# A change to a kernel

A Trainium2 kernel in Tile. Each change is traced through the code before it is run; then its result is given, and at the end why.

## The inputs

From the reference program:

~~~python
D_MODEL = 1024
BATCH = 1
SEQ = 1024
DEPTH = 2
CTX_LEN = 256
GRID_W = 64
EPS = 1e-6
N_MOD = 6
N_MIXERS = 4
GROUP_WIDTH = D_MODEL // N_MIXERS
MIX_WIDTH = N_MIXERS * GROUP_WIDTH
SSD_HEAD_DIM = 64
SSD_HEADS = GROUP_WIDTH // SSD_HEAD_DIM
SSD_GROUPS = 2
SSD_STATE = 128
SSD_CONV = 4
SSD_CHUNK = 128
SSD_CONV_CH = GROUP_WIDTH + 2 * SSD_GROUPS * SSD_STATE
SSD_IN = GROUP_WIDTH + SSD_CONV_CH + 2 * SSD_HEADS
LRU_WIDTH = GROUP_WIDTH
LRU_BLOCKS = 4
LRU_BLOCK_W = LRU_WIDTH // LRU_BLOCKS
LRU_CONV = 4
LRU_C = 8.0
LRU_IN = 2 * LRU_WIDTH
ATTN_HEAD_DIM = 64
ATTN_Q_HEADS = GROUP_WIDTH // ATTN_HEAD_DIM
ATTN_KV_HEADS = 2
ATTN_GQA = ATTN_Q_HEADS // ATTN_KV_HEADS
ATTN_IN = (ATTN_Q_HEADS + 2 * ATTN_KV_HEADS) * ATTN_HEAD_DIM
Q_BLOCK = 128
WINDOW = 128
ROPE_THETA = 10000.0
ROPE_AXIS_DIM = ATTN_HEAD_DIM // 2
IN_COLS = SSD_IN + LRU_IN + 2 * ATTN_IN
IN_SPLITS = (SSD_IN, SSD_IN + LRU_IN, SSD_IN + LRU_IN + ATTN_IN)
FFN_HIDDEN = 4 * D_MODEL
F32 = jnp.float32
~~~

The reference program's inputs, by name, type and shape:

~~~text
x: float32 [1, 1024, 1024]
c: float32 [1, 1024]
ctx: float32 [1, 256, 1024]
c_ctx: float32 [1024]
w_mod: float32 [2, 1024, 6144]
b_mod: float32 [2, 6144]
g_mix: float32 [2, 1024]
w_in: float32 [2, 1024, 2568]
ssd_conv_w: float32 [2, 4, 768]
ssd_conv_b: float32 [2, 768]
ssd_a_log: float32 [2, 2, 4]
ssd_dt_bias: float32 [2, 2, 4]
ssd_d: float32 [2, 4]
ssd_norm_g: float32 [2, 256]
lru_conv_w: float32 [2, 4, 256]
lru_conv_b: float32 [2, 256]
lru_lambda: float32 [2, 2, 256]
lru_w_a: float32 [2, 2, 4, 64, 64]
lru_b_a: float32 [2, 2, 256]
lru_w_i: float32 [2, 2, 4, 64, 64]
lru_b_i: float32 [2, 2, 256]
gqa_q_norm: float32 [2, 64]
gqa_k_norm: float32 [2, 64]
swa_q_norm: float32 [2, 64]
swa_k_norm: float32 [2, 64]
swa_sink: float32 [2, 4]
w_out: float32 [2, 1024, 1024]
g_ffn: float32 [2, 1024]
w_ffn1: float32 [2, 1024, 4096]
w_ffn2: float32 [2, 4096, 1024]
~~~

## The kernel

This version passes the check below. Parts that the changes do not touch are left out, as marked.

~~~python
from contextlib import ExitStack
import numpy as np
import concourse.bass as bass
from concourse import mybir
F32 = mybir.dt.float32
F32R = mybir.dt.float32r
AF = mybir.ActivationFunctionType
ALU = mybir.AluOpType
AX = mybir.AxisListType
P = 128
D = 1024
SEQ = 1024
CTX = 256
T = CTX + SEQ
KD = D // P
NT = T // P
DEPTH = 2
FFN = 4096
EPS = 1e-6
WU = 264
G_CTX = (0, 256)
G_LAT = ((256, 512), (768, 512))
G_ALL = (G_CTX,) + G_LAT
C_GMIX, C_GFFN, C_BMOD, C_SCW, C_SCB, C_SD, C_SG = 0, 8, 16, 64, 88, 94, 96
C_LCW, C_LCB, C_LAM, C_LBA, C_LBI, NPP = 98, 106, 108, 112, 116, 120
R_GC, R_GD, R_DTB, R_AL, R_SK, NRW = 0, 192, 384, 392, 400, 404
K_ID, K_ONE, K_LE, K_GE, K_WM, NCST = 0, 128, 256, 384, 512, 896
W_Z, W_X, W_B, W_C, W_DT = 0, 256, 512, 768, 1024
W_LG, W_LX, W_AC, W_AD = 1032, 1288, 1544, 2056
GELU_C = 0.7978845608028654
def f(ap):
    return ap.bitcast(F32)
class Net:
    def __init__(self, tc, ctx, I, out, dbg=None):
        self.tc, self.nc, self.I, self.out, self.dbg = tc, tc.nc, I, out, dbg or {}
        en = ctx.enter_context
        self.cp = en(tc.tile_pool(name="cp", bufs=1))
        self.up = en(tc.tile_pool(name="up", bufs=25))
        self.sp = en(tc.tile_pool(name="sp", bufs=16))
        self.wp = en(tc.tile_pool(name="wp", bufs=3))
        self.tp = en(tc.tile_pool(name="tp", bufs=6))
        self.pp = en(tc.tile_pool(name="pp", bufs=8, space=bass.MemoryType.PSUM))
        self.dp = en(tc.tile_pool(name="dp", bufs=1, space=bass.MemoryType.DRAM))
    def U(self, dt=F32):
        return self.up.tile([P, T], dt, tag="u", name="u")
    def S(self, n=512, dt=F32):
        return self.sp.tile([P, 512], dt, tag="s", name="s")[:, :n]
    def PS(self):
        return self.pp.tile([P, 512], F32, tag="ps", name="ps")
    def tiny(self, n, tag="t"):
        return self.tp.tile([P, 32], F32, tag=tag, name=tag)[:, :n]
    def const(self, shape, name, dt=F32):
        return self.cp.tile(list(shape), dt, tag=name, name=name)
    def copy_a(self, o, i, **k):
        self.nc.scalar.activation(o, i, AF.Copy, **k)
    def act(self, o, i, fn, **k):
        self.nc.scalar.activation(o, i, fn, **k)
    def stt(self, o, a, s, b, op0, op1):
        self.nc.vector.scalar_tensor_tensor(o, a, s, b, op0=op0, op1=op1)
    def mm3(self, o, ah, al, bh, bl, start, stop):
        mm = self.nc.tensor.matmul
        mm(o, ah, bh, start=start, stop=False)
        mm(o, ah, bl, start=False, stop=False)
        mm(o, al, bh, start=False, stop=stop)
    def save(self, name, ap):
        if name in self.dbg:
            self.nc.sync.dma_start(self.dbg[name], ap)
    def setup(self):
        nc = self.nc
        cst = self.const([P, NCST], "cst")
        nc.sync.dma_start(cst, self.I["cst"])
        self.ident = cst[:, K_ID:K_ID + P]
        self.ones = cst[:, K_ONE:K_ONE + P]
        self.le = cst[:, K_LE:K_LE + P]
# ... lines 75 to 88 left out
    def late_setup(self):
        nc = self.nc
        self.cos = self.const([P, 8, 64], "cos")
        nc.sync.dma_start(self.cos, self.I["cos"])
        self.sin = self.const([P, 8, 64], "sin")
        nc.sync.dma_start(self.sin, self.I["sin"])
# ... lines 95 to 97 left out
        pp = self.const([P, NPP], f"pp{l}")
# ... lines 99 to 105 left out
        sp = self.tiny(4)
# ... lines 107 to 113 left out
    def layer_rows(self, l):
        nc = self.nc
        p = self.L[l]
        rw = self.cp.tile([P, NRW], F32, tag="rw", name="rw")
        nc.sync.dma_start(rw, self.I["rw"][l:l + 1, :].to_broadcast([P, NRW]))
        ea = self.cp.tile([P, 8], F32, tag="ea", name="ea")
        self.act(ea, rw[:, R_AL:R_AL + 8], AF.Exp)
        p["rw"], p["ea"] = rw, ea
    def softplus(self, o, x, n):
        nc = self.nc
        tl = [self.tp.tile([P, 80], F32, tag="sf", name="sf", bufs=4)[:, :n] for _ in range(4)]
# ... lines 125 to 132 left out
        for c in (13.0, 11.0, 9.0, 7.0, 5.0, 3.0):
            self.stt(q, q, 1.0 / c, z, ALU.add, ALU.mult)
        self.stt(q, q, 1.0, s, ALU.add, ALU.mult)
        nc.vector.tensor_scalar(e, x, 0.0, None, op0=ALU.max)
        self.stt(o, q, 2.0, e, ALU.mult, ALU.add)
    def wsplit(self, loads, n):
        nc = self.nc
        raw = self.wp.tile([P, 4 * WU], F32, tag="raw", name="raw", bufs=2)[:, :n]
        for dst, src in loads(raw):
            nc.sync.dma_start(dst, src)
        wh = self.wp.tile([P, 4 * WU], F32R, tag="wh", name="wh")[:, :n]
        self.copy_a(wh, raw)
        wl = self.wp.tile([P, 4 * WU], F32R, tag="wl", name="wl")[:, :n]
        nc.gpsimd.tensor_sub(wl, raw, f(wh))
        return wh, wl
    def wcols(self, w, c0):
        return self.wsplit(lambda r: [(r.rearrange("p (k c) -> p k c", k=KD),
                                       w[:, c0:c0 + P].rearrange("(k p) c -> p k c", p=P))], 1024)
    def wrows(self, w, r0):
        return self.wsplit(lambda r: [(r, w[r0:r0 + P, :])], 1024)
    def mod_bank(self, l, b):
        nc = self.nc
        ps = self.PS()
        for k in range(KD):
            for hf in range(2):
                raw = self.wp.tile([P, 4 * WU], F32, tag="raw", name="raw", bufs=2)[:, :1024]
                c0 = 2048 * b + 1024 * hf
                nc.sync.dma_start(raw, self.I["w_mod"][l, k * P:(k + 1) * P, c0:c0 + 1024])
                for q in range(2):
                    cg = 2 * hf + q
                    nc.tensor.matmul(ps[32 * cg:32 * cg + 32, :], self.csil[:, k, :], raw[:, 512 * q:512 * q + 512],
                                     start=k == 0, stop=k == KD - 1, skip_group_check=True,
                                     tile_position=(0, 32 * cg))
        sb = self.S()
        self.copy_a(sb, ps)
        pt = self.PS()
        for q in range(4):
            nc.tensor.transpose(pt[:, q * P:(q + 1) * P], sb[:, q * P:(q + 1) * P], self.ident)
        m = self.L[l]["mods"]
        v = pt.rearrange("p (q c j) -> p c q j", q=4, c=4)[:, :, :, 0:2]
        bm = self.L[l]["pp"][:, C_BMOD + 16 * b:C_BMOD + 16 * b + 16].rearrange("p (c q) -> p c q", c=4)
        for st in range(2):
            nc.vector.tensor_add(m[:, 16 * b:16 * b + 16, st].rearrange("p (c q) -> p c q", c=4), v[:, :, :, st], bm)
    def mods(self, l, banks):
        nc = self.nc
        p = self.L[l]
        if "mods" not in p:
            p["mods"] = self.const([P, 48, 2], f"mods{l}")
            p["s"] = [self.const([P, 8, 2], f"ms{l}{i}") for i in range(2)]
        for b in banks:
            self.mod_bank(l, b)
            if b != 1:
                i, j, cg = (0, 1, C_GMIX) if b == 0 else (1, 4, C_GFFN)
                for st in range(2):
                    self.stt(p["s"][i][:, :, st], p["mods"][:, 8 * j:8 * j + 8, st], 1.0, p["pp"][:, cg:cg + 8],
                             ALU.add, ALU.mult)
    def load_x(self):
# ... lines 190 to 193 left out
        for t in range(NT):
            raw = self.wp.tile([P, 4 * WU], F32, tag="raw", name="raw", bufs=2)[:, :D]
            nc.sync.dma_start(raw, srcs[t])
            for hf in range(2):
                ps = self.PS()
                for q in range(4):
                    k = 4 * hf + q
# ... lines 201 to 208 left out
    def spill_x(self, xT):
        xd = []
        for k in range(KD):
            d = self.dp.tile([P, T], F32, tag=f"xd{self.nd}_{k}", name=f"xd{self.nd}_{k}")
            self.nc.sync.dma_start(d, xT[k])
            xd.append(d)
        self.nd += 1
        return xd
    nd = 0
    def unspill_x(self, xd, need_ctx):
        xT = []
        for k in range(KD):
            x = self.U()
            self.nc.sync.dma_start(x, xd[k])
            xT.append(x)
        return xT
    def norm(self, l, i, xT, groups):
        nc = self.nc
        p = self.L[l]
        hh = [self.U(F32R) for _ in range(KD)]
        hl = [self.U(F32R) for _ in range(KD)]
        for (t0, n) in groups:
            t = slice(t0, t0 + n)
            st = 1 if t0 < CTX else 0
            acc = self.S(n)
            for k in range(KD):
                if k == 0:
                    self.act(acc, xT[k][:, t], AF.Square)
                else:
                    sq = self.S(n)
                    self.act(sq, xT[k][:, t], AF.Square)
                    nc.vector.tensor_add(acc, acc, sq)
            nt = n // P
            pss = self.PS()
            for j in range(nt):
                nc.tensor.matmul(pss[:, j:j + 1], acc[:, j * P:(j + 1) * P], self.ones[:, 0:1], start=True, stop=True)
            ms = self.tiny(nt)
            nc.vector.tensor_scalar(ms, pss[:, :nt], 1.0 / D, EPS, op0=ALU.mult, op1=ALU.add)
            rs = self.tiny(nt)
            nc.gpsimd.tensor_tensor(rs, ms, self.mhalf.to_broadcast([P, nt]), op=ALU.pow)
            rb = self.PS()
            for j in range(nt):
                nc.tensor.transpose(rb[:, j * P:(j + 1) * P], rs[:, j:j + 1].to_broadcast([P, P]), self.ident)
            for k in range(KD):
                a = self.S(n)
                nc.vector.tensor_mul(a, xT[k][:, t], rb[:, :n])
                sc, sh = p["s"][i][:, k, st:st + 1], p["mods"][:, 24 * i + k, st:st + 1]
                nc.scalar.activation(hh[k][:, t], a, AF.Identity, scale=sc, bias=sh)
                nc.vector.tensor_scalar(a, a, sc, sh, op0=ALU.mult, op1=ALU.add)
                nc.gpsimd.tensor_sub(hl[k][:, t], a, f(hh[k][:, t]))
        return hh, hl
    def proj(self, w, h, groups, evac):
        hh, hl = h
        wh, wl = w
        for (t0, n) in groups:
            t = slice(t0, t0 + n)
            ps = self.PS()
            for k in range(KD):
                c = slice(k * P, k * P + P)
                self.mm3(ps[:, :n], wh[:, c], wl[:, c], hh[k][:, t], hl[k][:, t], k == 0, k == KD - 1)
            evac(ps[:, :n], t0, n)
    def conv(self, src, w, b, groups_lat_only=False):
        nc = self.nc
        o = self.U()
        segs = ((CTX, SEQ),) if groups_lat_only else ((0, CTX), (CTX, SEQ))
        for (t0, n) in segs:
            self.act(o[:, t0:t0 + n], src[:, t0:t0 + n], AF.Identity, scale=w[:, 2:3], bias=b)
            for k, s in ((0, -2), (1, -1), (3, 1)):
                a, e = t0 + max(0, -s), t0 + n - max(0, s)
                self.stt(o[:, a:e], src[:, a + s:e + s], w[:, k:k + 1], o[:, a:e], ALU.mult, ALU.add)
        return o
    def pcol(self, l, h, c0, groups):
        o = self.U()
        def ev(ps, t0, n):
            self.copy_a(o[:, t0:t0 + n], ps)
        self.proj(self.wcols(self.I["w_in"][l], c0), h, groups, ev)
        return o
    def unit_proj(self, l, h, base, kv, rope_r, with_dt):
# ... lines 287 to 292 left out
            def loads(r, kh=kh):
                r = r.rearrange("p (k c) -> p k c", k=4)
                def src(c0, n):
                    return w[512 * kh:512 * kh + 512, c0:c0 + n].rearrange("(k p) c -> p k c", p=P)
                ls = [(r[:, :, 0:128], src(base + 128 * kv, 128)),
                      (r[:, :, 128:192], src(base + 256 + 64 * kv, 64)),
                      (r[:, :, 192:256], src(base + 384 + 64 * kv, 64))]
                if with_dt:
                    ls.append((r[:, :, 256:264], src(W_DT, 8)))
                return ls
# ... lines 303 to 306 left out
        V = self.U(F32R).rearrange("p (c d) -> p c d", d=P)
        if with_dt:
            self.dtr = self.tp.tile([P, NT, 8], F32, tag="dtr", name="dtr", bufs=1)
        g = self.L[l]["rw"][:, rope_r:rope_r + 192]
        for tp in range(NT // 2):
# ... lines 312 to 344 left out
            nc.vector.tensor_mul(n1.rearrange("p (a g d) -> p a g d", a=2, d=64),
                                 qk.rearrange("p a (g d) -> p a g d", d=64),
                                 rs.rearrange("p (a g) -> p a g", a=2)[:, :, :, None].to_broadcast([P, 2, 3, 64]))
            n1v = n1.rearrange("p (a c) -> p a c", a=2)
            nc.gpsimd.tensor_mul(n1v, n1v, g[:, None, :].to_broadcast([P, 2, 192]))
            if tp > 0:
                ct = self.cos[:, 2 * tp - 2:2 * tp, :]
# ... lines 352 to 354 left out
                nc.vector.tensor_mul(n2.rearrange("p (a g d) -> p a g d", a=2, d=64), n14,
                                     ct[:, :, None, :].to_broadcast([P, 2, 3, 64]))
                n3 = self.S(384)
                for a in range(2):
# ... lines 359 to 361 left out
                    for hf in range(2):
                        nc.gpsimd.tensor_mul(y4[:, :, :, hf], x4[:, :, :, 1 - hf],
                                             s4[:, None, :, hf].to_broadcast([P, 3, 2, 16]))
                nc.vector.tensor_add(n2, n2, n3)
            else:
# ... lines 367 to 369 left out
            for a in range(2):
                s4, x3 = st[a], n2v[:, a].rearrange("p (g d) -> p g d", d=64)
                self.copy_a(s4[:, 0:2, 0].bitcast(F32R), x3[:, 0:2])
                self.copy_a(s4[:, 2, :, :].bitcast(F32R), x3[:, 2:3].to_broadcast([P, 2, 64]))
                nc.vector.tensor_sub(s4[:, 0:2, 1], x3[:, 0:2], s4[:, 0:2, 0])
                nc.vector.tensor_sub(s4[:, 3, :, :], x3[:, 2:3].to_broadcast([P, 2, 64]), s4[:, 2, :, :])
            for half in range(2):
                pt = self.PS()
                for gi in range(2):
                    for a in range(2):
                        nc.tensor.transpose(pt[:, gi * 256 + a * P:gi * 256 + a * P + P],
                                            st[a][:, 2 * half + gi].rearrange("p s d -> p (s d)"), self.ident)
                tk = slice(2 * tp * P, 2 * tp * P + 256)
                dst = qT if half == 0 else [kH, kL]
                self.copy_a(dst[0][:, tk], pt[:, 0:256])
                nc.vector.tensor_copy(dst[1][:, tk], pt[:, 256:512])
        return qT, kH, kL, V
    def attn_tile(self, unit, qt, banks, sink, mix):
        nc = self.nc
        qT, kH, kL, V = unit
        tq = slice(qt * P, qt * P + P)
        nb = len(banks)
        pr = []
        for hd in range(2):
            mx = self.tiny(nb + 1)
            src = []
            for b, (k0, n, mask) in enumerate(banks):
                ps = self.PS()[:, :n]
                ks = slice(k0, k0 + n)
                nc.tensor.matmul(ps, qT[hd][:, tq], kH[:, ks], start=True, stop=False)
                nc.tensor.matmul(ps, qT[hd][:, tq], kL[:, ks], start=False, stop=True)
                if mask is not None:
                    sb = self.S(n)
                    nc.vector.tensor_add(sb, ps, mask)
                    ps = sb
                nc.vector.reduce_max(mx[:, b:b + 1], ps, axis=AX.X)
                src.append(ps)
            nm = self.tiny(1)
            if sink is not None:
                nc.vector.tensor_copy(mx[:, nb:nb + 1], sink[:, hd:hd + 1])
                nc.vector.tensor_reduce(nm, mx, axis=AX.X, op=ALU.max, negate=True)
            else:
                nc.vector.tensor_reduce(nm, mx[:, :nb], axis=AX.X, op=ALU.max, negate=True)
            sm = self.tiny(nb + 1)
            pb = []
            for b, (k0, n, mask) in enumerate(banks):
                pe = self.S(n)
                self.act(pe, src[b], AF.Exp, bias=nm, accum_out=sm[:, b:b + 1])
                pb.append(pe)
            ns = nb
            if sink is not None:
                self.act(sm[:, nb:nb + 1], sink[:, hd:hd + 1], AF.Exp, bias=nm)
                ns = nb + 1
            sv = self.tiny(1)
            nc.vector.reduce_sum(sv, sm[:, :ns], axis=AX.X)
            nc.vector.reciprocal(sv, sv)
            for b, (k0, n, mask) in enumerate(banks):
                nc.gpsimd.tensor_scalar(pb[b], pb[b], sv, None, op0=ALU.mult)
            pr.append(pb)
        kcs = [(b, j, (k0 // P) + j) for b, (k0, n, _) in enumerate(banks) for j in range(n // P)]
        po = self.PS()
        for i in range(0, len(kcs), 2):
            two = kcs[i:i + 2]
            w = 256 * len(two)
            pt = self.PS()
            for e, (b, j, kc) in enumerate(two):
                for hd in range(2):
                    nc.tensor.transpose(pt[:, e * 256 + hd * P:e * 256 + hd * P + P], pr[hd][b][:, j * P:j * P + P],
                                        self.ident)
            th, tl = self.S(w, F32R), self.S(w, F32R)
            self.copy_a(th, pt[:, :w])
            nc.vector.tensor_sub(tl, pt[:, :w], f(th))
            for e, (b, j, kc) in enumerate(two):
                c = slice(e * 256, e * 256 + 256)
                nc.tensor.matmul(po[:, :256], V[:, kc, :], th[:, c], start=i + e == 0, stop=False)
                nc.tensor.matmul(po[:, :256], V[:, kc, :], tl[:, c], start=False, stop=i + e == len(kcs) - 1)
        lo = self.S(256)
        self.copy_a(lo[0:64], po[64:128, :256])
        for hd in range(2):
            nc.vector.tensor_add(mix[64 * hd:64 * hd + 64, tq], po[0:64, hd * P:hd * P + P], lo[0:64, hd * P:hd * P + P])
    def attention(self, l, unit, kind, kv, need_ctx):
        mix = self.U()
        sk = self.L[l]["rw"][:, R_SK + 2 * kv:R_SK + 2 * kv + 2]
        if need_ctx:
            for qt in range(2):
                self.attn_tile(unit, qt, [(0, 256, None)], sk if kind == "D" else None, mix)
        for qb in range(8):
            if kind == "C":
                banks, s = [(0, 512, None), (512, 512, None), (1024, 256, None)], None
            else:
                lo, hi = max(qb - 1, 0), min(qb + 2, 8)
                m0 = (lo - (qb - 1)) * P
                banks = [(CTX + lo * P, (hi - lo) * P, self.wmask[:, m0:m0 + (hi - lo) * P]), (0, 256, None)]
                s = sk
            self.attn_tile(unit, 2 + qb, banks, s, mix)
        return mix
    def ssd_dt(self, l):
        nc = self.nc
        p = self.L[l]
        c = {}
        def small(n):
            return self.tp.tile([P, NT, 2, 4], F32, tag=n, name=n, bufs=1)
        dt = small("dt")
        fl = "p c d h -> p (c d h)"
        self.softplus(dt.rearrange(fl), self.dtr.rearrange("p c d -> p (c d)"), 80)
        dA = small("dA")
        nc.vector.tensor_scalar(dA, dt, -1.0, None, op0=ALU.mult)
        nc.vector.tensor_mul(dA.rearrange("p c d h -> p c (d h)"), dA.rearrange("p c d h -> p c (d h)"),
                             p["ea"][:, None, :].to_broadcast([P, NT, 8]))
        ps = self.PS()
        for i, m in enumerate((self.le, self.ge, self.ones)):
            nc.tensor.matmul(ps[:, 80 * i:80 * i + 80], m, dA.rearrange(fl), start=True, stop=True)
        v = ps[:, 0:240].rearrange("p (i c d h) -> p i c d h", i=3, c=NT, d=2)
        ac = small("ac")
# ... lines 484 to 489 left out
        dc = small("dc")
        self.act(dc.rearrange(fl), ps[:, 160:240], AF.Exp)
        self.sd = dict(dt=dt, ac=ac, we=we, dc=dc)
        self.save(f"dt{l}", dt.rearrange(fl))
        self.save(f"ac{l}", ac.rearrange(fl))
    def ssd_unit(self, l, h, g, need_ctx):
        nc = self.nc
        p = self.L[l]
        hp, pp = p["hp"], p["pp"]
        lat_groups = G_ALL if need_ctx else G_LAT
        xyz = []
        for i, c0 in enumerate((W_X, W_B, W_C)):
            grp = lat_groups if i == 2 else G_ALL
            cc = 2 * i + g
            pre = self.pcol(l, h, c0 + P * g, grp)
            y = self.conv(pre, hp[:, 4 * cc:4 * cc + 4], hp[:, 24 + cc:25 + cc], groups_lat_only=(i == 2 and not need_ctx))
            for (t0, n) in grp:
                th = self.S(n)
                self.act(th, y[:, t0:t0 + n], AF.Tanh)
                self.stt(y[:, t0:t0 + n], th, 1.0, y[:, t0:t0 + n], ALU.add, ALU.mult)
            xyz.append(y)
        xT, bT, cT = xyz
        self.save(f"xT{l}{g}", xT)
        self.save(f"bT{l}{g}", bT)
        z = self.U()
        def evz(ps, t0, n):
            zh, th = self.S(n), self.S(n)
            self.copy_a(zh, ps, scale=0.5)
            self.act(th, ps, AF.Tanh, scale=0.5)
            self.stt(z[:, t0:t0 + n], th, 1.0, zh, ALU.add, ALU.mult)
        self.proj(self.wcols(self.I["w_in"][l], W_Z + P * g), h, lat_groups, evz)
        return xT, bT, cT, z
    def ssd_mix(self, l, g, ops, need_ctx):
        nc = self.nc
        pp = self.L[l]["pp"]
        xT, bT, cT, z = ops
        sd = self.sd
        hs = slice(2 * g, 2 * g + 2)
        HF = self.U().rearrange("p (c e) -> p c e", c=NT)
        HB = self.U().rearrange("p (c e) -> p c e", c=NT)
        SB = self.U().rearrange("p (c e) -> p c e", c=NT)
        X = self.U().rearrange("p (c e) -> p c e", c=NT)
        nc.vector.memset(HF[:, 0], 0.0)
        nc.vector.memset(HB[:, 1], 0.0)
        for c in range(NT):
            ck = slice(c * P, c * P + P)
            pt = self.PS()
            nc.tensor.transpose(pt[:, 0:P], xT[:, ck], self.ident)
            nc.tensor.transpose(pt[:, P:2 * P], bT[:, ck], self.ident)
            bk = self.S(P)
            self.copy_a(X[:, c], pt[:, 0:P])
            self.copy_a(bk, pt[:, P:2 * P])
            xw = self.S(256).rearrange("p (d h e) -> p d h e", d=2, h=2)
            for d in range(2):
                nc.gpsimd.tensor_mul(xw[:, d], X[:, c].rearrange("p (h e) -> p h e", h=2),
                                     sd["we"][:, c, d, hs][:, :, None].to_broadcast([P, 2, 64]))
            pst = self.PS()
            nc.tensor.matmul(pst[:, 0:256], bk, xw.rearrange("p d h e -> p (d h e)"), start=True, stop=True)
            if c + 1 < NT:
                for j in range(2):
                    e = slice(64 * j, 64 * j + 64)
                    self.stt(HF[:, c + 1, e], HF[:, c, e], sd["dc"][:, c, 0, 2 * g + j:2 * g + j + 1],
                             pst[:, 64 * j:64 * j + 64], ALU.mult, ALU.add)
            self.copy_a(SB[:, c], pst[:, P:2 * P])
        order = [1, 0] + list(range(NT - 1, 1, -1))
        for c, cn in zip(order[:-1], order[1:]):
            for j in range(2):
                e = slice(64 * j, 64 * j + 64)
                self.stt(HB[:, cn, e], HB[:, c, e], sd["dc"][:, c, 1, 2 * g + j:2 * g + j + 1], SB[:, c, e],
                         ALU.mult, ALU.add)
        yz = self.U()
        for (t0, n) in (G_ALL if need_ctx else G_LAT):
            py = self.PS()
            for c in range(t0 // P, (t0 + n) // P):
                ck = slice(c * P, c * P + P)
                oc = slice(c * P - t0, c * P - t0 + P)
                fb = self.PS()
                fb3 = fb.rearrange("p (q i) -> p q i", q=4)
                for d in range(2):
                    for j in range(2):
                        nc.tensor.transpose(fb3[:, 2 * d + j], sd["ac"][:, c, d, 2 * g + j:2 * g + j + 1].to_broadcast([P, P]),
                                            self.ident)
                ef = self.S()
                self.act(ef, fb, AF.Exp)
                ct = self.S()
                nc.vector.tensor_mul(ct.rearrange("p (q i) -> p q i", q=4), ef.rearrange("p (q i) -> p q i", q=4),
                                     cT[:, ck][:, None, :].to_broadcast([P, 4, P]))
                ds = self.S()
                for d in range(2):
                    for j in range(2):
                        q = 2 * d + j
                        a = sd["ac"][:, c, d, 2 * g + j:2 * g + j + 1]
                        nc.vector.tensor_scalar(ds[:, q * P:q * P + P], fb3[:, q], a, a, op0=ALU.min, op1=ALU.subtract)
                ee = self.S(256)
                nc.gpsimd.tensor_add(ee, ds[:, 0:256], ds[:, 256:512])
                self.act(ee, ee, AF.Exp)
                dm = self.S(256)
                for j in range(2):
                    e = slice(j * P, j * P + P)
                    hd = 2 * g + j
                    nc.gpsimd.tensor_scalar(dm[:, e], self.le, sd["dt"][:, c, 0, hd:hd + 1], None, op0=ALU.mult)
                    self.stt(dm[:, e], self.ge, sd["dt"][:, c, 1, hd:hd + 1], dm[:, e], ALU.mult, ALU.add)
                nc.gpsimd.tensor_mul(ee, ee, dm)
                pg = self.PS()
                nc.tensor.matmul(pg[:, 0:P], bT[:, ck], cT[:, ck], start=True, stop=True)
                mt = self.S(256)
                nc.vector.tensor_mul(mt.rearrange("p (q i) -> p q i", q=2), ee.rearrange("p (q i) -> p q i", q=2),
                                     pg[:, None, 0:P].to_broadcast([P, 2, P]))
                for j in range(2):
                    e = slice(64 * j, 64 * j + 64)
                    mms = [(X[:, c, e], mt[:, j * P:j * P + P])]
                    if c != 0:
                        mms.append((HF[:, c, e], ct[:, j * P:j * P + P]))
                    if c != 1:
                        mms.append((HB[:, c, e], ct[:, 256 + j * P:256 + j * P + P]))
                    for i, (lt, rh) in enumerate(mms):
                        nc.tensor.matmul(py[e, oc], lt, rh, start=i == 0, stop=i == len(mms) - 1,
                                         tile_position=(0, 64 * j), skip_group_check=True)
            t = slice(t0, t0 + n)
            yd = self.S(n)
            self.stt(yd, xT[:, t], pp[:, C_SD + g:C_SD + g + 1], py[:, :n], ALU.mult, ALU.add)
            nc.vector.tensor_mul(yz[:, t], yd, z[:, t])
        return yz
    def ssd_out(self, l, yz, need_ctx):
        nc = self.nc
        pp = self.L[l]["pp"]
        mix = [self.U() for _ in range(2)]
        for (t0, n) in (G_ALL if need_ctx else G_LAT):
            t = slice(t0, t0 + n)
            nt = n // P
            sq = self.S(n)
            s2 = self.S(n)
            self.act(sq, yz[0][:, t], AF.Square)
            self.act(s2, yz[1][:, t], AF.Square)
            nc.gpsimd.tensor_add(sq, sq, s2)
            pss = self.PS()
            for j in range(nt):
                nc.tensor.matmul(pss[:, j:j + 1], sq[:, j * P:(j + 1) * P], self.ones[:, 0:1], start=True, stop=True)
            ms, rs = self.tiny(nt), self.tiny(nt)
            nc.vector.tensor_scalar(ms, pss[:, :nt], 1.0 / 256.0, EPS, op0=ALU.mult, op1=ALU.add)
            nc.gpsimd.tensor_tensor(rs, ms, self.mhalf.to_broadcast([P, nt]), op=ALU.pow)
            rb = self.PS()
            for j in range(nt):
                nc.tensor.transpose(rb[:, j * P:(j + 1) * P], rs[:, j:j + 1].to_broadcast([P, P]), self.ident)
            for g in range(2):
                self.stt(mix[g][:, t], yz[g][:, t], pp[:, C_SG + g:C_SG + g + 1], rb[:, :n], ALU.mult, ALU.mult)
        return mix
    def lru_weights(self, l):
        nc = self.nc
        raw = self.wp.tile([P, 4 * WU], F32, tag="raw", name="raw", bufs=2)[:, :1024]
        nc.vector.memset(raw, 0.0)
        r3 = raw.rearrange("p (q c) -> p q c", q=8)
        for i, name in enumerate(("lru_w_a", "lru_w_i")):
            for d in range(2):
                for b in range(2):
# ... lines 645 to 647 left out
        wh = self.U(F32R)[:, :1024]
        wl = self.U(F32R)[:, :1024]
        self.copy_a(wh, raw)
        nc.gpsimd.tensor_sub(wl, raw, f(wh))
        return wh, wl
    def lru_unit(self, l, h, c, gw, need_ctx):
        nc = self.nc
        p = self.L[l]
        pp, hp, lk = p["pp"], p["hp"], p["lk"]
        lat_groups = G_ALL if need_ctx else G_LAT
        pre = self.pcol(l, h, W_LX + P * c, G_ALL)
        x = self.conv(pre, pp[:, C_LCW + 4 * c:C_LCW + 4 * c + 4], pp[:, C_LCB + c:C_LCB + c + 1])
        gl = self.U()
        def evg(ps, t0, n):
            gg, g2 = self.S(n), self.S(n)
            self.copy_a(gg, ps)
            self.act(g2, ps, AF.Square)
            nc.vector.tensor_scalar(g2, g2, 0.044715, 1.0, op0=ALU.mult, op1=ALU.add)
            nc.gpsimd.tensor_mul(g2, g2, gg)
            self.act(g2, g2, AF.Tanh, scale=GELU_C)
            self.stt(gl[:, t0:t0 + n], g2, 1.0, gg, ALU.add, ALU.mult)
# ... lines 669 to 672 left out
        wh, wl = gw
# ... lines 674 to 705 left out
        mix = self.U()
# ... lines 707 to 712 left out
    def spill(self, mix):
        d = self.dp.tile([P, T], F32, tag=f"m{self.nd}", name=f"m{self.nd}")
        self.nd += 1
        return d
    def store_mix(self, mix, need_ctx):
        d = self.spill(mix)
        t = slice(0 if need_ctx else CTX, T)
        self.nc.sync.dma_start(d[:, t], mix[:, t])
        return d
    def split_mix(self, m, need_ctx, in_dram=True):
        nc = self.nc
        t = slice(0 if need_ctx else CTX, T)
        if in_dram:
            x = self.U()
            nc.sync.dma_start(x[:, t], m[:, t])
        else:
            x = m
        mh, ml = self.U(F32R), self.U(F32R)
        self.copy_a(mh[:, t], x[:, t])
        nc.gpsimd.tensor_sub(ml[:, t], x[:, t], f(mh[:, t]))
        return mh, ml
    def acc_rows(self, l, gate, ws, acts, xT, groups, after=None):
        p = self.L[l]
        for (t0, n) in groups:
            st = 1 if t0 < CTX else 0
            t = slice(t0, t0 + n)
            for m in range(KD):
                ps = self.PS()
                c = slice(m * P, m * P + P)
                for j, (wh, wl) in enumerate(ws):
                    ah, al = acts[j](t0, n)
                    self.mm3(ps[:, :n], wh[:, c], wl[:, c], ah, al, j == 0, j == len(ws) - 1)
                self.stt(xT[m][:, t], ps[:, :n], p["mods"][:, 8 * gate + m, st:st + 1], xT[m][:, t], ALU.mult, ALU.add)
    def ffn(self, l, h, xT, groups):
        nc = self.nc
        w1, w2 = self.I["w_ffn1"][l], self.I["w_ffn2"][l]
        acts = {}
        def f1(fc):
            parts = {}
            def ev(ps, t0, n):
                r = self.S(n)
                self.act(r, ps, AF.Relu)
                nc.vector.tensor_mul(r, r, r)
                ah, al = self.S(n, F32R), self.S(n, F32R)
                self.copy_a(ah, r)
                nc.vector.tensor_sub(al, r, f(ah))
                parts[t0] = (ah, al)
            self.proj(self.wcols(w1, fc * P), h, groups, ev)
            return lambda t0, n: parts[t0]
        def f2(fs):
            ws = [self.wrows(w2, fc * P) for fc in fs]
            self.acc_rows(l, 5, ws, [acts.pop(fc) for fc in fs], xT, groups)
        NF = FFN // P
        for fc in range(NF):
            acts[fc] = f1(fc)
            if fc % 2 == 0 and fc >= 2:
                f2([fc - 2, fc - 1])
        f2([NF - 2, NF - 1])
    def layer(self, l, xT):
        need_ctx = l < DEPTH - 1
        groups = G_ALL if need_ctx else G_LAT
        self.layer_rows(l)
        h = self.norm(l, 0, xT, G_ALL)
        xd = self.spill_x(xT)
        del xT
        md = {}
        def attn(kind, kv, with_dt=False):
            base, rr = (W_AC, R_GC) if kind == "C" else (W_AD, R_GD)
            u = self.unit_proj(l, h, base, kv, rr, with_dt)
            if with_dt:
                self.ssd_dt(l)
            m = self.attention(l, u, kind, kv, need_ctx)
            self.save(f"mix{l}{kind}{kv}", m)
            return m
        md[4] = self.store_mix(attn("C", 0, True), need_ctx)
        yz = []
        for g in range(2):
            yz.append(self.ssd_mix(l, g, self.ssd_unit(l, h, g, need_ctx), need_ctx))
        for g, m in enumerate(self.ssd_out(l, yz, need_ctx)):
            self.save(f"mix{l}A{g}", m)
            md[g] = self.store_mix(m, need_ctx)
        gw = self.lru_weights(l)
        for c in range(2):
            m = self.lru_unit(l, h, c, gw, need_ctx)
            self.save(f"mix{l}B{c}", m)
            md[2 + c] = self.store_mix(m, need_ctx)
        if l == 0:
            self.mods(0, [1, 2])
        md[5] = self.store_mix(attn("C", 1), need_ctx)
        md[6] = self.store_mix(attn("D", 0), need_ctx)
        last = attn("D", 1)
        xT = self.unspill_x(xd, need_ctx)
        for pr in ((0, 1), (2, 3), (4, 5), (6, 7)):
            acts, ws = [], []
            for k in pr:
                mh, ml = self.split_mix(last if k == 7 else md[k], need_ctx, k != 7)
                acts.append(lambda t0, n, mh=mh, ml=ml: (mh[:, t0:t0 + n], ml[:, t0:t0 + n]))
                ws.append(self.wrows(self.I["w_out"][l], k * P))
            self.acc_rows(l, 2, ws, acts, xT, groups)
        h = self.norm(l, 1, xT, groups)
        if l + 1 < DEPTH:
            self.ffn_mods = True
        self.ffn(l, h, xT, groups)
        if l + 1 < DEPTH:
            self.mods(l + 1, [0, 1, 2])
        return xT
    def store_out(self, xT):
        nc = self.nc
        for t in range(2, NT):
            o = self.wp.tile([P, 4 * WU], F32, tag="raw", name="raw", bufs=2)[:, :D]
            for hf in range(2):
                ps = self.PS()
                for q in range(4):
                    k = 4 * hf + q
                    nc.tensor.transpose(ps[:, q * P:(q + 1) * P], xT[k][:, t * P:(t + 1) * P], self.ident)
                if hf:
                    nc.vector.tensor_copy(o[:, 512:1024], ps)
                else:
                    self.copy_a(o[:, 0:512], ps)
            nc.sync.dma_start(self.out[(t - 2) * P:(t - 1) * P, :], o)
    def run(self):
        self.setup()
        xT = self.load_x()
        self.mods(0, [0])
        self.late_setup()
        for l in range(DEPTH):
            xT = self.layer(l, xT)
        self.store_out(xT)
def build(tc, I, out, dbg=None):
    with ExitStack() as ctx:
        Net(tc, ctx, I, out, dbg).run()
# ... lines 844 to 860 left out
def layout(a):
    L = DEPTH
    def cols(v, n):
        return v.reshape(L, n, P).transpose(0, 2, 1)
    def taps(w, n):
        return w.reshape(L, 4, n, P).transpose(0, 3, 2, 1).reshape(L, P, 4 * n)
    pp = np.concatenate([
        cols(a["g_mix"], 8), cols(a["g_ffn"], 8), cols(a["b_mod"], 48),
        taps(a["ssd_conv_w"], 6), cols(a["ssd_conv_b"], 6), cols(np.repeat(a["ssd_d"], 64, axis=1), 2),
        cols(a["ssd_norm_g"], 2), taps(a["lru_conv_w"], 2), cols(a["lru_conv_b"], 2),
        cols(a["lru_lambda"].reshape(L, 512), 4), cols(a["lru_b_a"].reshape(L, 512), 4),
        cols(a["lru_b_i"].reshape(L, 512), 4)], axis=2)
# ... lines 873 to 880 left out
def kernel(**inputs):
# ... lines 882 to 887 left out
    I = {k: nc.dram_tensor("in_" + k, v.shape, mybir.dt.from_np(v.dtype), kind="ExternalInput").ap()
         for k, v in arrays.items()}
    out = nc.dram_tensor("out_0", (SEQ, D), F32, kind="ExternalOutput").ap()
# ... lines 891 to 895 left out
~~~

## The check

Each version is built for the chip and then run in the instruction-level simulator with its race detector on. The run must end, and the outputs must be finite and agree with the reference within bounds. A version can fail by a data race, a semaphore race, a deadlock, NaN or inf, wrong values, a read of memory that it has not written, or a refusal by the build. The simulator fills memory that was never written with NaN and refuses most reads of bytes that still belong to an earlier tile. Tile gives a tile its slot at its first write; tiles of one tag take their slots in the order in which the code first writes them, while other ready work may be reordered; a deadlock over slots is found when the kernel is built.

## Change 1, to the kernel above

~~~diff
--- before.py
+++ after.py
@@ -27,6 +27,7 @@
 K_ID, K_ONE, K_LE, K_GE, K_WM, NCST = 0, 128, 256, 384, 512, 896
 W_Z, W_X, W_B, W_C, W_DT = 0, 256, 512, 768, 1024
 W_LG, W_LX, W_AC, W_AD = 1032, 1288, 1544, 2056
+PSB = {"pm": 2, "qk": 3, "pt": 2, "po": 1}
 GELU_C = 0.7978845608028654
 def f(ap):
     return ap.bitcast(F32)
@@ -35,18 +36,20 @@
         self.tc, self.nc, self.I, self.out, self.dbg = tc, tc.nc, I, out, dbg or {}
         en = ctx.enter_context
         self.cp = en(tc.tile_pool(name="cp", bufs=1))
-        self.up = en(tc.tile_pool(name="up", bufs=25))
-        self.sp = en(tc.tile_pool(name="sp", bufs=16))
+        self.up = en(tc.tile_pool(name="up", bufs=24))
+        self.sp = en(tc.tile_pool(name="sp", bufs=10))
         self.wp = en(tc.tile_pool(name="wp", bufs=3))
         self.tp = en(tc.tile_pool(name="tp", bufs=6))
-        self.pp = en(tc.tile_pool(name="pp", bufs=8, space=bass.MemoryType.PSUM))
+        self.pp = en(tc.tile_pool(name="pp", bufs=1, space=bass.MemoryType.PSUM))
         self.dp = en(tc.tile_pool(name="dp", bufs=1, space=bass.MemoryType.DRAM))
     def U(self, dt=F32):
         return self.up.tile([P, T], dt, tag="u", name="u")
     def S(self, n=512, dt=F32):
         return self.sp.tile([P, 512], dt, tag="s", name="s")[:, :n]
-    def PS(self):
-        return self.pp.tile([P, 512], F32, tag="ps", name="ps")
+    def SP(self, n=512, dt=F32):
+        return self.sp.tile([P, 512], dt, tag="p", name="p", bufs=9)[:, :n]
+    def PS(self, tag="pm"):
+        return self.pp.tile([P, 512], F32, tag=tag, name=tag, bufs=PSB[tag])
     def tiny(self, n, tag="t"):
         return self.tp.tile([P, 32], F32, tag=tag, name=tag)[:, :n]
     def const(self, shape, name, dt=F32):
@@ -152,7 +155,7 @@
         return self.wsplit(lambda r: [(r, w[r0:r0 + P, :])], 1024)
     def mod_bank(self, l, b):
         nc = self.nc
-        ps = self.PS()
+        ps = self.PS("po")
         for k in range(KD):
             for hf in range(2):
                 raw = self.wp.tile([P, 4 * WU], F32, tag="raw", name="raw", bufs=2)[:, :1024]
@@ -165,7 +168,7 @@
                                      tile_position=(0, 32 * cg))
         sb = self.S()
         self.copy_a(sb, ps)
-        pt = self.PS()
+        pt = self.PS("pt")
         for q in range(4):
             nc.tensor.transpose(pt[:, q * P:(q + 1) * P], sb[:, q * P:(q + 1) * P], self.ident)
         m = self.L[l]["mods"]
@@ -239,14 +242,14 @@
                     self.act(sq, xT[k][:, t], AF.Square)
                     nc.vector.tensor_add(acc, acc, sq)
             nt = n // P
-            pss = self.PS()
+            pss = self.PS("po")
             for j in range(nt):
                 nc.tensor.matmul(pss[:, j:j + 1], acc[:, j * P:(j + 1) * P], self.ones[:, 0:1], start=True, stop=True)
             ms = self.tiny(nt)
             nc.vector.tensor_scalar(ms, pss[:, :nt], 1.0 / D, EPS, op0=ALU.mult, op1=ALU.add)
             rs = self.tiny(nt)
             nc.gpsimd.tensor_tensor(rs, ms, self.mhalf.to_broadcast([P, nt]), op=ALU.pow)
-            rb = self.PS()
+            rb = self.PS("pt")
             for j in range(nt):
                 nc.tensor.transpose(rb[:, j * P:(j + 1) * P], rs[:, j:j + 1].to_broadcast([P, P]), self.ident)
             for k in range(KD):
@@ -374,7 +377,7 @@
                 nc.vector.tensor_sub(s4[:, 0:2, 1], x3[:, 0:2], s4[:, 0:2, 0])
                 nc.vector.tensor_sub(s4[:, 3, :, :], x3[:, 2:3].to_broadcast([P, 2, 64]), s4[:, 2, :, :])
             for half in range(2):
-                pt = self.PS()
+                pt = self.PS("pt")
                 for gi in range(2):
                     for a in range(2):
                         nc.tensor.transpose(pt[:, gi * 256 + a * P:gi * 256 + a * P + P],
@@ -389,12 +392,12 @@
         qT, kH, kL, V = unit
         tq = slice(qt * P, qt * P + P)
         nb = len(banks)
-        pr = []
+        pr, rs = [], []
         for hd in range(2):
             mx = self.tiny(nb + 1)
             src = []
             for b, (k0, n, mask) in enumerate(banks):
-                ps = self.PS()[:, :n]
+                ps = self.PS("qk")[:, :n]
                 ks = slice(k0, k0 + n)
                 nc.tensor.matmul(ps, qT[hd][:, tq], kH[:, ks], start=True, stop=False)
                 nc.tensor.matmul(ps, qT[hd][:, tq], kL[:, ks], start=False, stop=True)
@@ -413,7 +416,7 @@
             sm = self.tiny(nb + 1)
             pb = []
             for b, (k0, n, mask) in enumerate(banks):
-                pe = self.S(n)
+                pe = self.SP(n)
                 self.act(pe, src[b], AF.Exp, bias=nm, accum_out=sm[:, b:b + 1])
                 pb.append(pe)
             ns = nb
@@ -423,15 +426,14 @@
             sv = self.tiny(1)
             nc.vector.reduce_sum(sv, sm[:, :ns], axis=AX.X)
             nc.vector.reciprocal(sv, sv)
-            for b, (k0, n, mask) in enumerate(banks):
-                nc.gpsimd.tensor_scalar(pb[b], pb[b], sv, None, op0=ALU.mult)
+            rs.append(sv)
             pr.append(pb)
         kcs = [(b, j, (k0 // P) + j) for b, (k0, n, _) in enumerate(banks) for j in range(n // P)]
-        po = self.PS()
+        po = self.PS("po")
         for i in range(0, len(kcs), 2):
             two = kcs[i:i + 2]
             w = 256 * len(two)
-            pt = self.PS()
+            pt = self.PS("pt")
             for e, (b, j, kc) in enumerate(two):
                 for hd in range(2):
                     nc.tensor.transpose(pt[:, e * 256 + hd * P:e * 256 + hd * P + P], pr[hd][b][:, j * P:j * P + P],
@@ -443,10 +445,14 @@
                 c = slice(e * 256, e * 256 + 256)
                 nc.tensor.matmul(po[:, :256], V[:, kc, :], th[:, c], start=i + e == 0, stop=False)
                 nc.tensor.matmul(po[:, :256], V[:, kc, :], tl[:, c], start=False, stop=i + e == len(kcs) - 1)
+        rb = self.PS("pt")
+        for hd in range(2):
+            nc.tensor.transpose(rb[:, hd * P:hd * P + P], rs[hd].to_broadcast([P, P]), self.ident)
         lo = self.S(256)
         self.copy_a(lo[0:64], po[64:128, :256])
+        nc.vector.tensor_add(lo[0:64], po[0:64, :256], lo[0:64])
         for hd in range(2):
-            nc.vector.tensor_add(mix[64 * hd:64 * hd + 64, tq], po[0:64, hd * P:hd * P + P], lo[0:64, hd * P:hd * P + P])
+            nc.vector.tensor_mul(mix[64 * hd:64 * hd + 64, tq], lo[0:64, hd * P:hd * P + P], rb[0:64, hd * P:hd * P + P])
     def attention(self, l, unit, kind, kv, need_ctx):
         mix = self.U()
         sk = self.L[l]["rw"][:, R_SK + 2 * kv:R_SK + 2 * kv + 2]
@@ -527,13 +533,14 @@
         hs = slice(2 * g, 2 * g + 2)
         HF = self.U().rearrange("p (c e) -> p c e", c=NT)
         HB = self.U().rearrange("p (c e) -> p c e", c=NT)
-        SB = self.U().rearrange("p (c e) -> p c e", c=NT)
         X = self.U().rearrange("p (c e) -> p c e", c=NT)
         nc.vector.memset(HF[:, 0], 0.0)
         nc.vector.memset(HB[:, 1], 0.0)
+        order = [1, 0] + list(range(NT - 1, 1, -1))
+        nxt = dict(zip(order[:-1], order[1:]))
         for c in range(NT):
             ck = slice(c * P, c * P + P)
-            pt = self.PS()
+            pt = self.PS("pt")
             nc.tensor.transpose(pt[:, 0:P], xT[:, ck], self.ident)
             nc.tensor.transpose(pt[:, P:2 * P], bT[:, ck], self.ident)
             bk = self.S(P)
@@ -543,27 +550,27 @@
             for d in range(2):
                 nc.gpsimd.tensor_mul(xw[:, d], X[:, c].rearrange("p (h e) -> p h e", h=2),
                                      sd["we"][:, c, d, hs][:, :, None].to_broadcast([P, 2, 64]))
-            pst = self.PS()
+            pst = self.PS("pt")
             nc.tensor.matmul(pst[:, 0:256], bk, xw.rearrange("p d h e -> p (d h e)"), start=True, stop=True)
             if c + 1 < NT:
                 for j in range(2):
                     e = slice(64 * j, 64 * j + 64)
                     self.stt(HF[:, c + 1, e], HF[:, c, e], sd["dc"][:, c, 0, 2 * g + j:2 * g + j + 1],
                              pst[:, 64 * j:64 * j + 64], ALU.mult, ALU.add)
-            self.copy_a(SB[:, c], pst[:, P:2 * P])
-        order = [1, 0] + list(range(NT - 1, 1, -1))
+            if c in nxt:
+                self.copy_a(HB[:, nxt[c]], pst[:, P:2 * P])
         for c, cn in zip(order[:-1], order[1:]):
             for j in range(2):
                 e = slice(64 * j, 64 * j + 64)
-                self.stt(HB[:, cn, e], HB[:, c, e], sd["dc"][:, c, 1, 2 * g + j:2 * g + j + 1], SB[:, c, e],
+                self.stt(HB[:, cn, e], HB[:, c, e], sd["dc"][:, c, 1, 2 * g + j:2 * g + j + 1], HB[:, cn, e],
                          ALU.mult, ALU.add)
         yz = self.U()
         for (t0, n) in (G_ALL if need_ctx else G_LAT):
-            py = self.PS()
+            py = self.PS("po")
             for c in range(t0 // P, (t0 + n) // P):
                 ck = slice(c * P, c * P + P)
                 oc = slice(c * P - t0, c * P - t0 + P)
-                fb = self.PS()
+                fb = self.PS("qk")
                 fb3 = fb.rearrange("p (q i) -> p q i", q=4)
                 for d in range(2):
                     for j in range(2):
@@ -590,7 +597,7 @@
                     nc.gpsimd.tensor_scalar(dm[:, e], self.le, sd["dt"][:, c, 0, hd:hd + 1], None, op0=ALU.mult)
                     self.stt(dm[:, e], self.ge, sd["dt"][:, c, 1, hd:hd + 1], dm[:, e], ALU.mult, ALU.add)
                 nc.gpsimd.tensor_mul(ee, ee, dm)
-                pg = self.PS()
+                pg = self.PS("pt")
                 nc.tensor.matmul(pg[:, 0:P], bT[:, ck], cT[:, ck], start=True, stop=True)
                 mt = self.S(256)
                 nc.vector.tensor_mul(mt.rearrange("p (q i) -> p q i", q=2), ee.rearrange("p (q i) -> p q i", q=2),
@@ -622,13 +629,13 @@
             self.act(sq, yz[0][:, t], AF.Square)
             self.act(s2, yz[1][:, t], AF.Square)
             nc.gpsimd.tensor_add(sq, sq, s2)
-            pss = self.PS()
+            pss = self.PS("po")
             for j in range(nt):
                 nc.tensor.matmul(pss[:, j:j + 1], sq[:, j * P:(j + 1) * P], self.ones[:, 0:1], start=True, stop=True)
             ms, rs = self.tiny(nt), self.tiny(nt)
             nc.vector.tensor_scalar(ms, pss[:, :nt], 1.0 / 256.0, EPS, op0=ALU.mult, op1=ALU.add)
             nc.gpsimd.tensor_tensor(rs, ms, self.mhalf.to_broadcast([P, nt]), op=ALU.pow)
-            rb = self.PS()
+            rb = self.PS("pt")
             for j in range(nt):
                 nc.tensor.transpose(rb[:, j * P:(j + 1) * P], rs[:, j:j + 1].to_broadcast([P, P]), self.ident)
             for g in range(2):
@@ -753,7 +760,7 @@
                 r = self.S(n)
                 self.act(r, ps, AF.Relu)
                 nc.vector.tensor_mul(r, r, r)
-                ah, al = self.S(n, F32R), self.S(n, F32R)
+                ah, al = self.SP(n, F32R), self.S(n, F32R)
                 self.copy_a(ah, r)
                 nc.vector.tensor_sub(al, r, f(ah))
                 parts[t0] = (ah, al)
@@ -767,6 +774,8 @@
             acts[fc] = f1(fc)
             if fc % 2 == 0 and fc >= 2:
                 f2([fc - 2, fc - 1])
+            if l + 1 < DEPTH and fc in (8, 14, 20):
+                self.mods(l + 1, [(fc - 8) // 6])
         f2([NF - 2, NF - 1])
     def layer(self, l, xT):
         need_ctx = l < DEPTH - 1
@@ -810,11 +819,7 @@
                 ws.append(self.wrows(self.I["w_out"][l], k * P))
             self.acc_rows(l, 2, ws, acts, xT, groups)
         h = self.norm(l, 1, xT, groups)
-        if l + 1 < DEPTH:
-            self.ffn_mods = True
         self.ffn(l, h, xT, groups)
-        if l + 1 < DEPTH:
-            self.mods(l + 1, [0, 1, 2])
         return xT
     def store_out(self, xT):
         nc = self.nc
~~~

### Trace

1. The diff, in order.
   - `PSB` gives PSUM tags pm 2, qk 3, pt 2, po 1.
   - `up` goes from 25 to 24 slots and `sp` tag "s" from 16 to 10. A new tag "p" has 9 slots through `SP`, and `PS(tag)` chooses the PSUM tag.
   - `mod_bank`, `norm`, `unit_proj` and `ssd_out` use po or pt in place of the shared tag.
   - `attn_tile`: scores use qk and exponentials use `SP`. Normalisation moves to the end, through `rs` and a transposed `rb`.
   - `ssd_mix`: `SB` is removed and the backward state contribution is copied straight into `HB[:, nxt[c]]`. The banks become po, qk and pt.
   - `ffn`: `ah` moves to `SP`, and `mods(l+1, ...)` is called at fc 8, 14 and 20. The calls at the end of `layer` go.

2. PSUM space: 2+3+2+1 = 8 tiles of 512 fp32, one 2 KiB bank each. The Trainium skill's PSUM page gives 8 banks per partition. Unseen `self.PS()` calls fall on pm, with two banks. The total fits exactly.

3. SBUF space: `up` loses 5120 B. "s" loses 6·2048 = 12288 B and "p" adds 9·2048 = 18432 B, so net growth is 1024 B. In bytes, the visible large parts are:
   - u 24·5120 = 122880, s 20480, p 18432: 161792.
   - raw 8448, wh 12672, wl 12672: 195584.
   - t 768, sf 1280, dtr 320, five small ones 1600: 199552.
   - cst 3584, cos and sin 4096, pp 960, rw 1616, ea 32, mods 768, ms 256: 210864.

   The usable limit is about 208 KiB, about 212,800 B, which leaves about 1,900 B. `csil` is indexed as 8 by 32 columns, 1024 B if stored so. `hp`, `lk` and `mhalf` are allocated in left-out lines of `setup` and `layer_params`. The exact total cannot be formed, but the visible parts stay below the limit.

4. Scores in qk: kind "C" has three banks per head, and `src` holds all three until the Exp. Three slots serve head 0. Head 1's first matmul waits for head 0's first Exp, which needs `nm` from head 0's maxima only. That chain moves forward. Kind "D" uses two banks at most.

5. "p" in attention: kind "C" holds 3·2 = 6 exponentials until the transposes, out of 9. The next tile's first three fit beside them, and its fourth waits for transposes that do not depend on it. That closes.

6. Deferred normalisation: `rs[hd]` is `sv`, written by `reciprocal` before the transpose. `rb[q, hd*P + i]` becomes sv of query i for every q, and `po` columns hd·128+i belong to query i. Scaling after the V product is algebraically the same. `tensor_add(lo[0:64], po[0:64, :256], lo[0:64])` has one PSUM input and `tensor_mul` has only `rb` in PSUM, within the one-PSUM-input rule. `tiny` has six slots: with head 0's `sv` kept, head 1 needs mx, nm, sm and sv, five live. Both checks come out clean.

7. HB without SB: `order` = 1,0,9,8,...,2, so `nxt` = {1:0, 0:9, 9:8, ..., 3:2}. At c=0 the copy fills HB[9], at c=1 HB[0], at c=9 HB[8]. c=2 has no successor and is skipped. HB[1] is only the memset. The recurrence then reads HB[cn] as the addend and writes it in place with identical indices. Every HB chunk is written before it is read, with the same value SB supplied. The arithmetic holds.

8. Does `ffn` fit the smaller tags? At layer 0, with three groups, three values of fc are open just before `f2`: nine `ah` in 9 slots of "p". On "s" there are nine `al` plus the current `r`, 10 of 10. At fc=2 the last `ev` has eight old `al`, `r` and the new `al`: 10. `f2` then releases six. At fc=8, 14 and 20 the bank build comes after `f2`, when only three `al` remain, so `sb` finds a slot. This is tight but not stuck.

9. Mods timing: `mods(1,[0])`, `[1]` and `[2]` write `mods1` and need `self.L[1]["pp"]`. `layer_params` is left out in part and the original call stood at the same level, before layer 1. Tile orders the reads. In `mod_bank`, po has one slot, and no other po user is open inside `ffn`.

10. Slots of "u", now 24. `norm`: xT 8 + hh 8 + hl 8 = 24, which fits exactly. Attention: h 16, then qT (two), kH, kL and V, then mix = 22. After unspill, h is dead.

11. `ssd_mix` in the same count, for g=0: h 16; xT, bT, cT, z 4, making 20; HF, HB, X make 23; `yz` makes 24. It fits.

12. For g=1, does anything free a slot? The first call's result sits in the list `yz` and is read only by `ssd_out` as `yz[0][:, t]`, after g=1. The live set is h 16, yz[0] 1, xT, bT, cT, z 4, and HF, HB, X 3, which is 24. Then `yz = self.U()` takes its slot at `nc.vector.tensor_mul(yz[:, t], yd, z[:, t])` in the first group, as a 25th tile.

13. Could one of the 24 be released before that write? Each has readers in later groups:
    - `xT` in `yd` and `z` in the product.
    - `bT` and `cT` in the `pg` matmul, `cT` also in `ct`.
    - `X`, `HF` and `HB` in the `mms` matmuls.
    - The 16 h tiles are read by `lru_unit`'s `pcol` and the later `attn` calls, yz[0] by `ssd_out`.

    Layer 0 has three groups, so after group (0,256) the readers of (256,512) and (768,512) are outstanding. Even in the last group the reader of `z` is the writing instruction itself. `pre` tiles are already free and do not count.

14. Check on the old version: 16+1+4 = 21, plus HF, HB, SB, X = 25. `SB`'s last read is the HB recurrence, which precedes the `yz` write, so `yz` reused SB's slot and the peak stayed 25. Removing SB takes the first peak to 24 but leaves the second at 25, because `yz` no longer inherits a slot. The write of `yz` waits for a release whose readers come after that write in the "u" order: the next "u" tiles and `ssd_out` depend on it. Reordering other ready work frees none of the 24, since the vector write of group 0 is itself needed for yz[1], which `ssd_out` needs to free yz[0], while later groups write the same unallocated tile.

15. Could the later groups' matmuls run ahead and free bT, X, HF or HB? `py` is on po with one slot. Group 0's `py` is read by `yd`, which does not need `yz`, so those groups might be scheduled ahead: py(1), py(2), with `yd` tiles held in "s". Then bT, cT, X, HF and HB could be released without `yz`. This relies on the scheduler bypassing a blocked vector instruction. A scheduler that stalls at the slot request finds nothing freed in program order. This is the one way out, and it weakens step 14's certainty.

16. Weighing: PSUM, attention, HB values and ffn close. The "u" count of 25 against 24 at g=1 in layer 0 is the first fault, met when slots are assigned at build. The escape in step 15 is possible only by bypassing. The forecast is a slot deadlock reported at the build.

Verdict before the run: it deadlocks (chance of passing: 27 in 100).

### Result

The version passed the check.

## Why change 1 passed

A near version deadlocked:

~~~text
DeadlockException: Deadlock detected!
Tile s_10561 (needed by I-10563, InstTensorTensor from kernel.py::765) is waiting for a slot of tag 's' (without tag= or offset=, a tile's tag is its name) of pool 'sp' (bufs=10); all of that tag's slots are held by s_10426, s_10427, s_10458, s_10459, s_10490, s_10491, s_10528, s_10529, s_10557, s_10560.
Tile wh_10904 (needed by I-10905, InstActivation from kernel.py::58) is waiting for a slot of tag 'wh' (without tag= or offset=, a tile's tag is its name) of pool 'wp' (bufs=3); all of that tag's slots are held by wh_10598, wh_10700, wh_10706.
[cut]
~~~

From that version to this one:

~~~diff
--- before.py
+++ after.py
@@ -47,6 +47,6 @@
     def S(self, n=512, dt=F32):
         return self.sp.tile([P, 512], dt, tag="s", name="s")[:, :n]
-    def SP(self, n=512):
-        return self.sp.tile([P, 512], F32, tag="p", name="p", bufs=9)[:, :n]
+    def SP(self, n=512, dt=F32):
+        return self.sp.tile([P, 512], dt, tag="p", name="p", bufs=9)[:, :n]
     def PS(self, tag="pm"):
         return self.pp.tile([P, 512], F32, tag=tag, name=tag, bufs=PSB[tag])
@@ -761,5 +761,5 @@
                 self.act(r, ps, AF.Relu)
                 nc.vector.tensor_mul(r, r, r)
-                ah, al = self.S(n, F32R), self.S(n, F32R)
+                ah, al = self.SP(n, F32R), self.S(n, F32R)
                 self.copy_a(ah, r)
                 nc.vector.tensor_sub(al, r, f(ah))
~~~

The tightest places are the `ffn` slots and the `u` slots.

In layer 0 each `fc` has three groups. By the last `ev` of fc=2, nine `ah` are live, which is all of "p" (`bufs=9`). On "s" there are eight older `al`, `r` and the new `al`, exactly 10. `f2([fc - 2, fc - 1])` then frees six of each. The line that holds this is `ah, al = self.SP(n, F32R), self.S(n, F32R)`.

The near version drew both from "s". The ten listed holders fit three pairs of fc=0, one pair of fc=1, then `r` and `ah` of fc=1's second group (likely s_10557 and s_10560). s_10561, needed by an `InstTensorTensor`, is likely that group's `al`. Nine of the ten holders wait for `f2`, whose "pm" banks are first written after those of fc=2; the tenth, `r`, waits for the subtraction that writes this `al`. The new `dt` argument lets `SP` supply F32R tiles.

For `u`, `ssd_mix` at g=1 wants a 25th tile while 24 are held. The matmuls of later groups and `yd` do not read the output `yz`, so they can run first and release `bT`, `cT`, `X`, `HF` and `HB`. That is likely what happens: the stated rule lets other ready work be reordered. The near version also has this code, and its message names a tile in `ffn`, past that point.

On a chip. No chip run of this version is shown, and a pass in the simulator leaves that open.

The trace in hindsight. Step 14 went wrong. It says "Reordering other ready work frees none of the 24", and step 13 rests on readers in later groups without asking whether those readers need `yz`. Step 14's claim that the releasing readers come after the `yz` write, and step 16's "first fault", fall with it.

They do not. `py` is closed by `self.stt(yd, xT[:, t], ..., py[:, :n], ...)`, which reads `xT` and `py`; only `nc.vector.tensor_mul(yz[:, t], yd, z[:, t])` touches the waiting tile. "po" therefore frees after each `yd`. On "s", two waiting `yd` plus the six larger per-chunk tiles `ef`, `ct`, `ds`, `ee`, `dm` and `mt` make 8 of 10, and three `yd` fit once the last group is done.

Step 15 found this path but treated it as a doubtful exception. The stated check already allows other ready work to be reordered, and fixes only the first-write order within a tag.

Step 8 counted the `ffn` slots correctly, and the near version's message agrees with it. The byte sum in step 3 also recounts to 210864.

To carry over. When a pool loses slots, count live tiles at the waiting first write, then check whether the holders' remaining readers truly depend on that write: it is a deadlock only when every holder does, directly or indirectly, for example through the order of a tag. In a loop that keeps results for a later consumer, count them per tag up to that consumer.
